# A change to a kernel

A Trainium2 kernel in Tile for eight cores. Each change is traced through the code before it is run; then its result is given, and at the end why.

## The inputs

From the reference program:

~~~python
D_MODEL = 1024
BATCH = 1
SEQ = 256
DEPTH = 2
GRID_W = 64
CTX_LEN = 256
M_HEADS = 4
M_DQK = 128
M_DV = 256
M_CHUNK = 64
M_QK = M_HEADS * M_DQK
M_V = M_HEADS * M_DV
M_GATES = 2 * 2 * M_HEADS
A_HEADS = 8
A_KV_HEADS = 2
A_GROUP = A_HEADS // A_KV_HEADS
A_HD = 128
A_Q = A_HEADS * A_HD
A_KV = A_KV_HEADS * A_HD
Q_BLOCK = 128
ROPE_THETA = 10000.0
C_WIDTH = D_MODEL
CONV_K = 3
D_FF = 4 * D_MODEL
N_MOD = 6
EPS = 1e-6
COL_SIZES = (M_QK, M_QK, M_V, M_V, M_GATES, A_Q, A_KV, A_KV, C_WIDTH, C_WIDTH, C_WIDTH, D_MODEL, D_MODEL, D_MODEL)
IN_COLS = sum(COL_SIZES)
kernel_name = 'hybrid_mlstm_gqa_shortconv_prefix_block'
_drawn_inputs = setup_float32
def setup_float32(seed: int = 0) -> dict:
    key = jax.random.key(0)
    ks = jax.random.split(key, 24)
    nrm = jax.random.normal
    f32 = jnp.float32
    ib = 0.1 * nrm(ks[8], (DEPTH, 2, 1, M_HEADS), f32)
    fb = 3.0 + jnp.linspace(0.0, 3.0, M_HEADS, dtype=f32)[None, None, None, :] + 0.1 * nrm(ks[9], (DEPTH, 2, 1, M_HEADS), f32)
    return {
        'x': nrm(ks[0], (BATCH, SEQ, D_MODEL), f32),
        'c': nrm(ks[1], (BATCH, D_MODEL), f32),
        'ctx': nrm(ks[2], (BATCH, CTX_LEN, D_MODEL), f32),
        'c_ctx': nrm(ks[3], (D_MODEL,), f32),
        'w_ada': nrm(ks[4], (DEPTH, D_MODEL, N_MOD * D_MODEL), f32) * (0.5 * D_MODEL ** -0.5),
        'b_ada': 0.02 * nrm(ks[5], (DEPTH, N_MOD * D_MODEL), f32),
        'norm1': 1.0 + 0.05 * nrm(ks[6], (DEPTH, D_MODEL), f32),
        'norm2': 1.0 + 0.05 * nrm(ks[7], (DEPTH, D_MODEL), f32),
        'w_in': nrm(ks[10], (DEPTH, D_MODEL, IN_COLS), f32) * D_MODEL ** -0.5,
        'mlstm_gate_b': jnp.concatenate([ib, fb], axis=2),
        'mlstm_norm': 1.0 + 0.05 * nrm(ks[11], (DEPTH, M_V), f32),
        'q_norm': 1.0 + 0.05 * nrm(ks[12], (DEPTH, A_HD), f32),
        'k_norm': 1.0 + 0.05 * nrm(ks[13], (DEPTH, A_HD), f32),
        'conv_w': nrm(ks[14], (DEPTH, CONV_K, C_WIDTH), f32) * CONV_K ** -0.5,
        'w_proj_m': nrm(ks[15], (DEPTH, M_V, D_MODEL), f32) * M_V ** -0.5,
        'w_proj_a': nrm(ks[16], (DEPTH, A_Q, D_MODEL), f32) * A_Q ** -0.5,
        'w_proj_c': nrm(ks[17], (DEPTH, C_WIDTH, D_MODEL), f32) * C_WIDTH ** -0.5,
        'w_out': nrm(ks[18], (DEPTH, D_MODEL, D_MODEL), f32) * D_MODEL ** -0.5,
        'w_up': nrm(ks[19], (DEPTH, D_MODEL, D_FF), f32) * D_MODEL ** -0.5,
        'w_down': nrm(ks[20], (DEPTH, D_FF, D_MODEL), f32) * D_FF ** -0.5,
        'final_norm': 1.0 + 0.05 * nrm(ks[21], (D_MODEL,), f32),
    }
def setup_float32(seed=0):
    import zlib
    import numpy as np
    out = dict(_drawn_inputs(seed))
    spreads = {}
    factors = {'mlstm_norm': 8.0, 'q_norm': 8.0, 'k_norm': 8.0}
    for name, (base, spread) in spreads.items():
        noise = np.random.default_rng([zlib.crc32(name.encode()), seed]).standard_normal(out[name].shape)
        drawn = base * np.exp(spread * noise) if base else spread * noise
        out[name] = __import__('jax').numpy.asarray(drawn.astype(out[name].dtype))
    for name, factor in factors.items():
        out[name] = (out[name] * factor).astype(out[name].dtype)
    return out
def setup_inputs():
    return {k: jnp.asarray(v).astype(jnp.bfloat16) for k, v in setup_float32(0).items()}
~~~

## The kernel

This version passes the check below. Parts that the changes do not touch are left out, as marked.

~~~python
import numpy as np
import concourse.bass as bass
from concourse import mybir
BF = mybir.dt.bfloat16
F32 = mybir.dt.float32
AF = mybir.ActivationFunctionType
OP = mybir.AluOpType
AX = mybir.AxisListType
EPS = 1e-6
COL = dict(mq=0, mk=512, mv=1024, mo=2048, mg=3072, aq=3088, ak=4112, av=4368,
           u=4624, gb=5648, gc=6672, ga=7696, gB=8720, gC=9744)
GROUPS = [list(range(8))]
NEG = -1.0e30
def input_shard_spec():
    return {}
def _tables():
    pos = np.arange(256)
    inv = 10000.0 ** (-np.arange(32, dtype=np.float32) / 32.0)
    ang = np.stack([pos // 64, pos % 64], -1).astype(np.float32)[:, :, None] * inv.astype(np.float32)
    cs, sn = np.cos(ang), np.sin(ang)
    cosf = np.stack([cs, cs], 2).reshape(256, 128)
    sinf = np.stack([-sn, sn], 2).reshape(256, 128)
# ... lines 23 to 35 left out
def kernel(tc, ins, outs):
    K(tc, ins, outs).run()
class K:
    def __init__(self, tc, ins, outs):
        self.tc, self.ins, self.outs, self.nc = tc, ins, outs, tc.nc
        self.last_mm = {}
    def mm(self, out, lhsT, rhs, start, stop, key):
        tc, nc = self.tc, self.nc
        i = nc.tensor.matmul(out, lhsT, rhs, start=start, stop=stop)
        self._chain(i, key)
        return i
    def tr(self, out, in_, ident, key):
        i = self.nc.tensor.transpose(out, in_, ident)
        self._chain(i, key)
        return i
    def _chain(self, i, key):
        k = id(key)
        if k in self.last_mm and not getattr(self, "ordered", False):
            self.tc.add_manual_dep(i.ins, self.last_mm[k][0].ins.name, mybir.DependencyInfo(
                mybir.DependencyClass.NoSync, mybir.DependencyReason.DATA), reason="bank order")
        self.last_mm[k] = (i, key)
    def psum(self, dt=F32):
        self.np_ = getattr(self, "np_", 0) + 1
        n = 512 if dt == F32 else 1024
        return self.pp.tile([128, n], dt, name=f"ps{self.np_}", tag="ps")
    def warm(self, n):
        p = self.psum()
        for _ in range(n):
            self.mm(p[:], self.ones[:], self.ones[:].unsqueeze(1).to_broadcast([128, 4, 128]), True, True, p)
    def sb(self, shape, dt, name, tag=None, bufs=None):
        kw = {}
        if bufs:
            kw["bufs"] = bufs
        return self.pool.tile(shape, dt, name=name, tag=tag or name, **kw)
    def keep(self, shape, dt, name):
        d = self.__dict__.setdefault("kept", {})
        if name not in d:
            d[name] = self.sb(shape, dt, name)
        return d[name]
    def rsqrt(self, ms, name):
        y = self.sb(list(ms.shape), F32, name + "y", tag="nwy", bufs=2)
        self.nc.gpsimd.tensor_scalar(y[:], ms, EPS, None, op0=OP.add)
        self.nc.gpsimd.tensor_tensor(y[:], y[:], self.mhalf[:].to_broadcast(list(ms.shape)), op=OP.pow)
        return y
    def rsqrt_act(self, src, shape, scale, name):
        x = self.sb(shape, F32, name + "l", tag="lnx", bufs=2)
        y = self.sb(shape, F32, name + "e", tag="lny", bufs=2)
        self.nc.scalar.activation(x[:], src, AF.Sqrt, bias=self.eps[:, 0:1], scale=scale)
        self.nc.vector.reciprocal(y[:], x[:])
        return y
    def act_table(self, f, dep=None):
        d = self.sb([128, 1], F32, "tdum", bufs=2)
        self.nc.scalar.activation(d[:], self.eps[:] if dep is None else dep, f, scale=0.0, bias=self.eps[:, 0:1])
    def run(self):
        tc, nc, ins = self.tc, self.nc, self.ins
        self.pid = pid = nc.partition_id()
        self.head = pid // 2
        self.half = pid % 2
        with tc.tile_pool(name="sb", bufs=1) as self.pool, \
                tc.tile_pool(name="w", bufs=1) as self.wp, \
                tc.tile_pool(name="ps", bufs=8, space=bass.MemoryType.PSUM) as self.pp:
            self.body()
    def after(self, inst, dep):
        self.tc.add_manual_dep(inst.ins, dep.ins.name, mybir.DependencyInfo(
            mybir.DependencyClass.Sync, mybir.DependencyReason.DATA), reason="DMA queue order")
    def ld(self, out, in_, gate=None):
        i = self.nc.sync.dma_start(out=out, in_=in_)
        if gate is not None:
            self.after(i, gate)
        return i
    def load_win(self, l, names, gate=None):
        nc, ins, wp, pid = self.nc, self.ins, self.wp, self.pid
        w = ins["w_in"]
        W = self.W
        def src(c0, off, n):
            return w[l, :, bass.ds(off + c0, n)].rearrange("(k p) c -> p k c", p=128)
        for nm in names:
            n = dict(mg=16, mv=256, mo=256, at=384).get(nm, 128)
            W[nm] = wp.tile([128, 8, n], BF, name=f"w{nm}{l}", tag="w" + nm)
# ... lines 115 to 124 left out
    def load_post(self, l, names, gate=None):
        nc, ins, wp, pid = self.nc, self.ins, self.wp, self.pid
        W = self.W
        for nm in names:
            if nm[0] == "p":
                W[nm] = wp.tile([128, 8, 128], BF, name=f"w{nm}{l}", tag="w" + nm)
                src = ins["w_proj_" + nm[1]][l, :, bass.ds(pid * 128, 128)].rearrange("(k p) c -> p k c", p=128)
            elif nm == "out":
                W[nm] = wp.tile([128, 8, 1024], BF, name=f"wout{l}", tag="wout")
# ... lines 134 to 136 left out
            elif nm == "up":
                W[nm] = wp.tile([128, 8, 512], BF, name=f"wup{l}", tag="wup")
                src = ins["w_up"][l, :, bass.ds(pid * 512, 512)].rearrange("(k p) c -> p k c", p=128)
            else:
                W[nm] = wp.tile([128, 4, 1024], BF, name=f"wdown{l}", tag="wdown")
                src = ins["w_down"][l, bass.ds(pid * 512, 512), :].rearrange("(j p) c -> p j c", p=128)
            self.ld(W[nm][:], src, gate)
    def load_ada(self, l, c0, n, parts, gate=None):
        o = 0
        for t in parts:
            m = t.shape[2]
            self.ld(t, self.ins["w_ada"][l, :, bass.ds(self.pid * n + (c0 + o), m)].rearrange("(k p) c -> p k c", p=128), gate)
            o += m
    def mods(self, parts, bias, dst):
        n = sum(t.shape[2] for t in parts) // 128
        pm = self.psum()
# ... lines 153 to 162 left out
    def body(self):
        tc, nc, ins, pid = self.tc, self.nc, self.ins, self.pid
        sb, psum = self.sb, self.psum
        from concourse.masks import make_identity
        q, g = nc.sync, nc.gpsimd
        self.W = {}
        ENG = mybir.EngineType
# ... lines 170 to 172 left out
        adaA = self.wp.tile([128, 8, 256], BF, name="adaA", tag="wmo")
# ... lines 174 to 181 left out
        self.modB0 = sb([128, 8, 4, 2], F32, "modB0")
# ... lines 183 to 193 left out
        with tc.manual_schedule(engines={ENG.PE, ENG.Activation, ENG.DVE, ENG.SP, ENG.Pool}):
# ... lines 195 to 208 left out
            with tc.collective(replica_groups=GROUPS, shared_outs=[self.modA[:]], sems=1) as cc:
# ... lines 210 to 233 left out
                for i in range(4):
                    s, j = divmod(i, 2)
                    if j == 0:
                        jk = sb([128, 1024], BF, "jk", tag="xo")
                        nc.scalar.activation(jk[:], xin[s][:, j, :], AF.Square, accum_out=hs[:, i:i + 1])
                    else:
# ... lines 240 to 246 left out
                D = sb([128, 2, 4, 128], BF, "D", tag="GS")
# ... lines 248 to 255 left out
            for k in range(8):
# ... lines 257 to 260 left out
                px.append(p)
            self.load_win(0, ("mg", "mk"), mA)
            self.load_win(0, ("mq", "mv"))
            q.dma_start(out=rows[16:20, :], in_=ins["b_ada"][0, bass.ds(pid * 512 + 2048, 512)].rearrange("(k p) -> k p", p=128))
            q.dma_start(out=rows[20:26, :], in_=ins["b_ada"][1, bass.ds(pid * 768, 768)].rearrange("(k p) -> k p", p=128))
            q.dma_start(out=rows[26:34, :], in_=ins["norm1"][1].rearrange("(k p) -> k p", p=128))
            self.load_win(0, ("at", "u"))
            q.dma_start(out=rows[34:50, :], in_=ins["norm2"][:, :].rearrange("l (k p) -> (l k) p", p=128))
            q.dma_start(out=rows[50:58, :], in_=ins["final_norm"][:].rearrange("(k p) -> k p", p=128))
            q.dma_start(out=rows[58:64, :], in_=ins["conv_w"][:, :, bass.ds(pid * 128, 128)].rearrange("l k p -> (l k) p"))
            self.load_win(0, ("gc", "gb", "mo"))
            q.dma_start(out=mgain_b[:], in_=ins["mlstm_norm"][:, bass.ds(self.head * 256, 256)].partition_broadcast(128))
            q.dma_start(out=xrow[0:32, :], in_=ins["x"][0, bass.ds(pid * 32, 32), :])
            q.dma_start(out=xrow[32:64, :], in_=ins["ctx"][0, bass.ds(pid * 32, 32), :])
            self.load_win(0, ("gC", "gB", "ga"))
        self.sel = sb([128, 2], F32, "sel")
# ... lines 277 to 288 left out
        G = sb([128, 8, 2], F32, "G00")
        nc.vector.scalar_tensor_tensor(G[:], sc1, 1.0, colA[:, 8:16].unsqueeze(2).to_broadcast([128, 8, 2]), op0=OP.add, op1=OP.mult)
        sh = self.modcol(0, 0)
        B0 = {}
        for s in range(2):
            B0["xn1_%d" % s] = sb([128, 8, 256], BF, f"xn1_{s}_0", tag=f"X{s}")
        for k in range(8):
            nc.scalar.activation(B0["xn1_1"][:, k, :], px[k][:, 256:512], AF.Identity, bias=sh[:, k, 1:2], scale=G[:, k, 1:2])
            nc.vector.tensor_scalar(B0["xn1_0"][:, k, :], px[k][:, 0:256], G[:, k, 0:1], sh[:, k, 0:1], op0=OP.mult, op1=OP.add)
        self.gb = sb([128, 2], F32, "gb")
        self.ngb = sb([128, 2], F32, "ngb")
# ... lines 300 to 303 left out
        def late_setup():
            pt2 = psum(BF)
            self.tr(pt2[:, 0:128], rows[:], ident[:], pt2)
            self.cols = cols = sb([128, 128], F32, "cols")
            nc.vector.tensor_copy(cols[:, 18:28], pt2[:, 16:26])
            nc.vector.tensor_copy(cols[:, 36:44], pt2[:, 26:34])
            nc.vector.tensor_copy(cols[:, 44:74], pt2[:, 34:64])
            pxt = psum(BF)
            for k in range(8):
                self.tr(pxt[:, k * 64:(k + 1) * 64], xrow[:, k * 128:(k + 1) * 128], ident[0:64, 0:64], pxt)
            self.xres = [sb([128, 8, 32], F32, f"xres{s}") for s in range(2)]
            for s in range(2):
                nc.vector.tensor_copy(self.xres[s][:], pxt[:, 0:512].rearrange("p (k s t) -> p k s t", k=8, s=2)[:, :, s, :])
        self.late_setup = late_setup
        with tc.manual_schedule(engines={ENG.PE, ENG.Pool}):
            self.ordered = True
            for nm in ("yc", "ya", "ym"):
                B0[nm] = sb([128, 8, 512], BF, f"{nm}0", tag=nm)
            adaB = self.wp.tile([128, 8, 512], BF, name="adaB", tag="wup")
            self.load_ada(0, 2048, 512, [adaB[:]])
            with tc.collective(replica_groups=GROUPS, shared_outs=[B0[nm][:] for nm in ("yc", "ya", "ym")] + [self.modB0[:]], sems=4) as cc:
                self.cc, self.sem_i = cc, 0
                W1 = {}
                def swap(f):
                    W0, self.W = self.W, W1
                    f()
                    self.W = W0
                def late():
                    late_setup()
                    self.load_post(0, ("out",), self.last_tm)
                def modb0():
                    self.mods([adaB[:]], self.cols[:, 18:22], self.modB0)
                    self.make_G(0, 1)
                    self.load_post(0, ("up",))
                    swap(lambda: self.load_win(1, ("u", "gc")))
                self.load_post(0, ("pc", "pa", "pm"))
                for _ in self.mixers(0, B0, {"late": late, "mod": modb0}):
                    pass
        with tc.manual_schedule(engines={ENG.PE, ENG.Pool, ENG.DVE, ENG.Activation}):
            B0.update(C0 := self.ybufs(0))
            B1 = {"xn1_%d" % s: sb([128, 8, 256], BF, f"xn1_{s}_1", tag=f"X{s}") for s in range(2)}
            with tc.collective(replica_groups=GROUPS, shared_outs=[t[:] for t in C0.values()] + [t[:] for t in B1.values()] + [self.modB1[:]], sems=11) as cc:
                self.cc, self.sem_i = cc, 0
                self.act_table(AF.Sqrt, self.th[:, 2, 0:1])
                shift_rows, s1, s2, sq2, stat2, up, down, fin = self.post(0, B0)
                xn = [None, None]
                th = self.last_th
                s1()
                swap(lambda: self.load_win(1, ("at",), (th, th, self.last_mb)))
                shift_rows(0)
                s2(0)
# ... lines 355 to 362 left out
                ada1 = [self.wp.tile([128, 8, c], BF, name=f"ada1{t}", tag=t) for t, c in (("wmo", 256), ("wgC", 128), ("wgB", 128), ("wga", 128), ("wmq", 128))]
                parts = [t[:] for t in ada1]
                self.load_ada(1, 0, 768, parts, self.last_r2)
                up(0, (1,))
                self.gains(1)
                up(1, (0,))
                down(0)
                swap(lambda: self.load_win(1, ("gb",), self.last_snd))
                up(1, (1,))
                self.mods(parts, self.cols[:, 22:28], self.modB1)
                swap(lambda: self.load_win(1, ("mg", "mk"), self.last))
                self.W, Wp = W1, self.W
                self.load_post(1, ("pc",), self.last)
# ... lines 376 to 379 left out
                def n0():
                    self.norm_ag(0, xn[0], 1, 0, 32, B1["xn1_0"])
                down(1, {1: n0})
                self.warm(3)
                swap(lambda: self.load_win(1, ("mq", "mv", "mo"), self.last_snd))
                swap(lambda: self.load_post(1, ("pa",), self.last_snd))
                def ctx():
                    xn[1] = fin(1)
                    self.norm_ag_a(1, xn[1], 1, 0, 32)
                def ctx2():
                    self.norm_ag_b(1, 1, 0, 32, B1["xn1_1"])
                    g.tensor_copy(self.spad[:, :, 0:65:64], self.modcol(1, 3))
# ... lines 392 to 394 left out
                next(l1)
            for nm in ("yc", "ya", "ym"):
                B1[nm] = sb([128, 8, 256], BF, f"{nm}1", tag=nm)
            with tc.collective(replica_groups=GROUPS, shared_outs=[B1[nm][:] for nm in ("yc", "ya", "ym")], sems=3) as cc:
                self.cc, self.sem_i = cc, 0
                next(l1, None)
            B1.update(C1 := self.ybufs(1))
            with tc.collective(replica_groups=GROUPS, shared_outs=[t[:] for t in C1.values()], sems=8) as cc:
                self.cc, self.sem_i = cc, 0
                self.act_table(AF.Sqrt, self.th[:, 2, 0:1])
                shift_rows, s1, s2, sq2, stat2, up, down, fin = self.post(1, B1)
# ... lines 406 to 415 left out
                for s in range(2):
                    xf[s] = fin(s)
            fin = [sb([128, 8, 128], BF, f"fin{s}", tag=("yc", "ya")[s]) for s in range(2)]
            rr = [sb([128, 8, 16], F32, f"rr{s}") for s in range(2)]
            with tc.collective(replica_groups=GROUPS, shared_outs=[f[:] for f in fin + rr], sems=4) as cc:
                self.cc, self.sem_i = cc, 0
                for s in range(2):
                    xb = sb([128, 8, 16], BF, "fxb", tag="nxb32", bufs=2)
# ... lines 424 to 434 left out
                            self.mm(pr[:, 0:1], rr[s][0:1].rearrange("p r t -> p (r t)"), self.onef[0:1, :], True, True, pr)
                    rc = sb([128, 1], F32, "rc", bufs=2)
                    nc.vector.tensor_copy(rc[:], pr[:, 0:1])
                    fs = sb([128, 1024], BF, f"fs{s}", tag=f"X{s}")
                    nc.scalar.activation(fs[:, 0:384], pf[0][:, 0:384], AF.Copy, scale=rc[:])
                    nc.vector.tensor_scalar(fs[:, 384:1024], pf[1][:, 0:640], rc[:], None, op0=OP.mult)
                    ov = self.outs[0][0, :, :].rearrange("(r q t) f -> q r t f", r=8, q=2, t=16)
                    nc.sync.dma_start(out=ov[s], in_=fs[:])
    def ybufs(self, l):
        sb = self.sb
        T = 256 if l == 0 else 128
        B = {}
        for s in range(2):
            B["ma%d" % s] = sb([128, 8, T // 8], BF, f"ma{s}_{l}", tag=f"ma{s}")
            B["sr%d" % s] = sb([128, 8, T // 8], BF, f"sr{s}_{l}", tag=f"sr{s}")
            B["xn2_%d" % s] = sb([128, 8, T], BF, f"xn2_{s}_{l}", tag=("P", "rSI")[s])
            B["rb%d" % s] = sb([128, 8, 8, T // 8], BF, f"rb{s}_{l}", tag=("xo", "rQ")[s])
        return B
    def bcast(self, dst, src, pat, kind="repeat"):
        return self.bcast_ap(dst[:], dst, src, pat, kind)
    def bcast_ap(self, dst_ap, dst, src, pat, kind="repeat"):
        cc = self.cc
        s = cc.sems[self.sem_i]
        self.sem_i += 1
        inc = cc.remote_dma_broadcast_einops(dst_ap, src, remote_sem=s, **{kind: pat})
        cc.wait_inc(s, inc, acquire=[dst_ap])
    def modcol(self, l, j):
        if l == 0 and j < 2:
            t, o = self.modA, j * 8
        elif l == 0:
            t, o = self.modB0, (j - 2) * 8
        else:
            t, o = self.modB1, j * 8
        return t[:].rearrange("p r u s -> p (r u) s")[:, o:o + 8, :]
    def make_G(self, l, which):
        j = 0 if which == 0 else 3
        g0 = (28 if which == 0 else 44) + l * 8
        G = self.sb([128, 8, 2], F32, f"G{l}{which}")
        gc = self.cols[:, g0:g0 + 8].unsqueeze(2).to_broadcast([128, 8, 2])
        if l == 0:
            self.nc.vector.scalar_tensor_tensor(G[:], self.modcol(l, j + 1), 1.0, gc, op0=OP.add, op1=OP.mult)
        else:
            self.nc.gpsimd.tensor_scalar(G[:], self.modcol(l, j + 1), 1.0, None, op0=OP.add)
            self.nc.gpsimd.tensor_tensor(G[:], G[:], gc, op=OP.mult)
        self.G[l, which] = G
    def square(self, x, t):
        sq = self.sb([128, 8, 32], BF, "sq", bufs=2)
        self.nc.scalar.activation(sq[:, :, 0:t], x[:], AF.Square)
        return sq
    def sumsq(self, sq, t):
        ps = self.psum()
        for k in range(8):
            self.mm(ps[:, 0:t], self.ones[:], sq[:, k, 0:t], k == 0, k == 7, ps)
        return ps
    def stat(self, x, t):
        return self.rsqrt_act(self.sumsq(self.square(x, t), t)[:, 0:t], [128, t], 1.0 / 1024, "st")
    def norm_ag(self, s, x, l, which, t, dst, ms=None):
        self.norm_ag_a(s, x, l, which, t)
        self.norm_ag_b(s, l, which, t, dst)
    def norm_ag_a(self, s, x, l, which, t):
        xg = self.sb([128, 8, 32], F32, "nxg", tag="mg0", bufs=2)
        self.nc.gpsimd.tensor_tensor(xg[:, :, 0:t], x[:], self.G[l, which][:, :, s:s + 1].to_broadcast([128, 8, t]), op=OP.mult)
        self.ng = xg, self.square(x, t)
    def norm_ag_b(self, ms, l, which, t, dst):
        nc, sb = self.nc, self.sb
        bc = lambda ap: ap[:, :, ms:ms + 1].to_broadcast([128, 8, t])
        xg, sq = self.ng
        r = self.rsqrt_act(self.sumsq(sq, t)[:, 0:t], [128, t], 1.0 / 1024, "st")
        nc.vector.tensor_tensor(xg[:, :, 0:t], xg[:, :, 0:t], r[:].unsqueeze(1).to_broadcast([128, 8, t]), op=OP.mult)
        xb = sb([128, 8, t], BF, "nxb", tag=f"nxb{t}", bufs=2)
        self.last_xn = nc.vector.tensor_tensor(xb[:], xg[:, :, 0:t], bc(self.modcol(l, 0 if which == 0 else 3)), op=OP.add)
        self.bcast_ap(dst[:].rearrange("p k (r t) -> p k r t", r=8), dst, xb[:], "R p k t -> S p k R t")
    def gains(self, l):
        sb, g = self.sb, self.nc.gpsimd
        self.GC = GC = sb([128, 2, 2, 128], F32, "GC")
        self.GS = GS = sb([128, 2, 2, 128], F32, "GS")
        qg = self.qkg[:, l, :, :]
        for i in range(2):
            g.tensor_tensor(GC[:, i], self.rope[:, i, 0, :].unsqueeze(1).to_broadcast([128, 2, 128]), qg, op=OP.mult)
        qgv = qg.rearrange("p j (a h f) -> p (j a) h f", a=2, h=2)
        for i in range(2):
            for h in range(2):
                sv = self.rope[:, i, 1, :].rearrange("p (a h f) -> p a h f", a=2, h=2)[:, :, h, :]
                for j in range(2):
                    g.tensor_tensor(GS[:, i, j].rearrange("p (a h f) -> p a h f", a=2, h=2)[:, :, h, :], sv, qgv[:, 2 * j:2 * j + 2, 1 - h, :], op=OP.mult)
    def mixers(self, l, B, hooks):
        nc, tc, sb, psum, W, mm = self.nc, self.tc, self.sb, self.psum, self.W, self.mm
        full = l == 0
        ns = 2 if full else 1
        n = ns * 256
        xl, xc = B["xn1_0"], B["xn1_1"]
        seg = (xc, xl)
        v, a_, g = nc.vector, nc.scalar, nc.gpsimd
        v2 = lambda ap: ap.rearrange("p (s t) -> p s t", s=2)
        st = {}
        xo = sb([128, 8, 2, 128], BF, f"xo{l}", tag="xo")
        SI = sb([128, 2, 512], F32, f"rSI{l}", tag="rSI")
        SP, IT = SI[:, 0, :], SI[:, 1, :]
        kT = sb([128, 512], BF, "kT")
        qT = sb([128, 2, 128], BF, "qT")
        VA = self.keep([128, 4, 257], BF, "VA")
        wgx = self.keep([128, 8, 128], BF, "wgx")
        ssq = sb([128, 8], F32, "ssq")
        if l == 0:
            v.memset(wgx[:], 0.0)
            g.memset(VA[:, :, 256:257], 1.0)
        g.memset(SI[:], 0.0)
        if not full:
            g.memset(ssq[:], 1.0)
        def own():
            self.last_xo = v.tensor_copy(xo[:, :, 0, :], xl[:, :, bass.ds(self.half * 128, 128)])
            if full:
                v.tensor_copy(xo[:, :, 1, :], xc[:, :, bass.ds(self.half * 128, 128)])
        def gate_w():
            wv = W["mg"][:].rearrange("p k (d t h) -> p k t d h", d=2, t=2)
            v.tensor_copy(wgx[:].rearrange("p k (t d m) -> p k t d m", t=2, d=2)[:, :, :, :, 0:1], wv[:, :, :, :, bass.ds(self.head, 1)])
        def gates(i):
            pg = st["pg", i] = psum()
            for k in range(8):
                mm(pg[:, 0:256], wgx[:, k, :], seg[i][:, k, :], k == 0, k == 7, pg)
        def gates_f(*segs):
            for i in segs:
                pg, o = st["pg", i], i * 256
                self.last_sp = a_.activation(SP[0:1, o:o + 256], pg[64:65, 0:256], AF.Softplus, bias=self.ngb[64:65, l:l + 1], scale=-1.0)
                a_.activation(SP[32:33, o:o + 256], pg[96:97, 0:256][:, ::-1], AF.Softplus, bias=self.ngb[96:97, l:l + 1], scale=-1.0)
        def gates_i(*segs):
            for i in segs:
                pg, o = st["pg", i], i * 256
                a_.activation(IT[0:1, o:o + 256], pg[0:1, 0:256], AF.Identity, bias=self.gb[0:1, l:l + 1])
                a_.activation(IT[32:33, o:o + 256], pg[32:33, 0:256][:, ::-1], AF.Identity, bias=self.gb[32:33, l:l + 1])
        def chain():
            self.act_table(AF.Exp, SP[:, 0:1])
            with tc.high_priority():
                NB = sb([128, 512], F32, "rNB")
                v.tensor_tensor_scan(NB[:], self.onef[:].to_broadcast([128, 512]), SP[:], 0.0, op0=OP.mult, op1=OP.add)
                A = sb([128, 512], F32, "rA")
                v.tensor_tensor(A[:], IT[:], NB[:], op=OP.add)
            Q = sb([128, 2, 512], F32, f"rQ{l}", tag="rQ")
            with tc.high_priority():
                TA = self.TA
                a_.copy(TA[0:1, :], A[0:1, :])
                a_.copy(v2(TA[32:33, :]), v2(A[32:33, :])[:, :, ::-1])
                g.tensor_tensor(TA[64:65, :], A[0:1, :], TA[0:1, :], op=OP.subtract)
                g.tensor_tensor(v2(TA[96:97, :]), v2(A[32:33, :])[:, :, ::-1], v2(TA[32:33, :]), op=OP.subtract)
                v.tensor_tensor_scan(Q[:, 0, :], A[:], A[:], 0.0, op0=OP.max, op1=OP.max)
            OWN = self.keep([128, 2, 2, 128], F32, "rOWN")
            if l == 0:
                g.memset(OWN[:], 0.0)
            def pick(e, q):
                q4 = Q[:, q, :].rearrange("p (s t) -> p s t", s=2)
                e.tensor_copy(OWN[0:1, q], q4[0:1, :, bass.ds(self.half * 128, 128)])
                e.tensor_copy(OWN[32:33, q, :, ::-1], q4[32:33, :, bass.ds((1 - self.half) * 128, 128)])
            with tc.high_priority():
                pick(v, 0)
                tm = self.TM[:].rearrange("p s t -> p (s t)")
                ow = OWN[:, 0].rearrange("p s t -> p (s t)")
                v.tensor_copy(tm[0:33, :], ow[0:33, :])
                self.last_tm = v.tensor_tensor(tm[64:97, :], ow[0:33, :], tm[0:33, :], op=OP.subtract)
            v.tensor_tensor(Q[:, 1, :], NB[:], Q[:, 0, :], op=OP.subtract)
            pick(v, 1)
            st.update(OWN=OWN)
        def split_rows(c0):
            A, TA, c1 = st["A"], self.TA, c0 + 256
            a_.copy(TA[0:1, c0:c1], A[0:1, c0:c1])
            self.last_ta = a_.copy(TA[32:33, c0:c1], A[32:33, c0:c1][:, ::-1])
            g.tensor_tensor(TA[64:65, c0:c1], A[0:1, c0:c1], TA[0:1, c0:c1], op=OP.subtract)
            g.tensor_tensor(TA[96:97, c0:c1], A[32:33, c0:c1][:, ::-1], TA[32:33, c0:c1], op=OP.subtract)
        def chain_lat():
            NB = st["NB"] = sb([128, 512], F32, "rNB")
            A = st["A"] = sb([128, 512], F32, "rA")
            Q = sb([128, 2, 512], F32, "rQ1", tag="rQ")
            OWN = st["OWN"] = self.keep([128, 2, 2, 128], F32, "rOWN")
# ... lines 607 to 610 left out
            for q, src in ((0, Q[:, 0, 256:512]), (1, NB[:, 256:512])):
                v.tensor_copy(OWN[0:1, q, 1, :], src[0:1, bass.ds(self.half * 128, 128)])
                v.tensor_copy(OWN[32:33, q, 1, ::-1], src[32:33, bass.ds((1 - self.half) * 128, 128)])
            split_rows(256)
        def chain_ctx():
            NB, A, OWN = st["NB"], st["A"], st["OWN"]
            r = slice(0, 33)
            mc = sb([128, 2], F32, "mc")
            v.tensor_tensor_scan(NB[r, 0:256], self.onef[r].to_broadcast([33, 256]), SP[r, 0:256], 0.0, op0=OP.mult, op1=OP.add)
            v.tensor_scalar(mc[r, 1:2], NB[r, 255:256], -1.0, None, op0=OP.mult)
            v.scalar_tensor_tensor(A[r, 0:256], NB[r, 0:256], NB[r, 255:256], IT[r, 0:256], op0=OP.subtract, op1=OP.add)
            v.tensor_reduce(mc[r, 0:1], A[r, 0:256], axis=AX.X, op=OP.max)
            split_rows(0)
            v.tensor_scalar(OWN[r, 0, 1, :], OWN[r, 0, 1, :], mc[r, 0:1], mc[r, 1:2], op0=OP.max, op1=OP.max)
            v.tensor_copy(self.TM[r, 1, :], OWN[r, 0, 1, :])
            self.last_tm = v.tensor_tensor(self.TM[64:97, 1, :], OWN[r, 0, 1, :], self.TM[r, 1, :], op=OP.subtract)
            v.tensor_tensor(OWN[r, 1, 1, :], OWN[r, 1, 1, :], OWN[r, 0, 1, :], op=OP.subtract)
        def mk(i):
            pk = psum()
            for k in range(8):
                mm(pk[:, 0:256], W["mk"][:, k, :], seg[i][:, k, :], k == 0, k == 7, pk)
            a_.copy(kT[:, i * 256:(i + 1) * 256], pk[:, 0:256])
        def mq():
            pq = psum()
            for k in range(8):
                mm(pq[:, 0:128 * ns], W["mq"][:, k, :], xo[:, k, 0:ns, :], k == 0, k == 7, pq)
            a_.activation(qT[:, 0:ns, :], pq[:, 0:128 * ns].rearrange("p (s t) -> p s t", t=128), AF.Copy, scale=128.0 ** -0.5)
        def mv(i):
            pv = psum()
            for j in range(2):
                for k in range(8):
                    mm(pv[:, j * 256:(j + 1) * 256], seg[i][:, k, j * 128:(j + 1) * 128], W["mv"][:, k, :], k == 0, k == 7, pv)
            a_.copy(VA[:, 2 * i:2 * i + 2, 0:256], pv[:].rearrange("p (j c) -> p j c", j=2))
        QK = sb([128, 4, 2, 128], BF, "QK")
        vA = sb([128, 4, 128], BF, "vA")
        qkT = sb([128, 2, 4, 128], BF, "qkT")
        def at(s):
            at_mm(s)
            at_sq(s)
            at_va(s)
            at_r(s)
            at_xn(s)
        def at_mm(s, js=(0, 1)):
            c0 = 0 if (full or s == 0) else 128
            pa = st.setdefault(("at", s), ([], c0))[0]
            for j in js:
                p = psum()
                for k in range(8):
                    mm(p[:, c0:384], (xl, xc)[s][:, k, j * 128:(j + 1) * 128], W["at"][:, k, c0:384], k == 0, k == 7, p)
                pa.append(p)
        def at_sq(s, js=(0, 1)):
            pa, c0 = st["at", s]
            junk = sb([128, 128], F32, "junk")
            for j in js:
                i, p = 2 * s + j, pa[j]
                if c0 == 0:
                    a_.activation(junk[:], p[:, 0:128], AF.Square, scale=128.0 ** -0.5, accum_out=ssq[:, 2 * i:2 * i + 1])
                a_.activation(junk[:], p[:, 128:256], AF.Square, scale=128.0 ** -0.5, accum_out=ssq[:, 2 * i + 1:2 * i + 2])
        def at_r(s):
            h = st["at", s][1] // 128
            st["ra", s] = self.rsqrt(ssq[:, 4 * s + h:4 * s + 4:1 + h], "ra")
        def at_va(s):
            for j in range(2):
                a_.copy(vA[:, 2 * s + j, :], st["at", s][0][j][:, 256:384])
        def at_xn(s):
            pa, c0 = st["at", s]
            ra = st["ra", s]
            qg = self.qkg[:, l, :, :]
            if s == 0:
                XN = st["XN"] = sb([128, 2, 2, 128], F32, "XN")
# ... lines 681 to 687 left out
        def rope():
            XN = st["XN"]
            XA = sb([128, 2, 2, 128], F32, "XA")
            XB = sb([128, 2, 2, 128], F32, "XB")
            f = lambda ap: ap.rearrange("p a b (x h f) -> p (a b x) h f", x=2, h=2)
            g.tensor_tensor(f(XB[:])[:, :, 0, :], f(XN[:])[:, :, 1, :], f(self.GS[:])[:, :, 0, :], op=OP.mult)
            v.tensor_tensor(XA[:], XN[:], self.GC[:], op=OP.mult)
            v.tensor_tensor(f(XB[:])[:, :, 1, :], f(XN[:])[:, :, 0, :], f(self.GS[:])[:, :, 1, :], op=OP.mult)
            v.tensor_tensor(QK[:, 0:2], XA[:], XB[:], op=OP.add)
        def at_t():
            pt = psum(BF)
            for i in range(4):
                for j in range(2):
                    if j == 0 and not full and i >= 2:
                        continue
                    self.tr(pt[:, (j * 4 + i) * 128:(j * 4 + i + 1) * 128], QK[:, i, j, :], self.ident[:], pt)
            nq = 4 if full else 2
            v.tensor_copy(qkT[:, 0, 0:nq, :], pt[:, 0:128 * nq].rearrange("p (i t) -> p i t", t=128))
            a_.copy(qkT[:, 1], pt[:, 512:1024].rearrange("p (i t) -> p i t", t=128))
        def conv_mm(mid=None):
            pgc, pu, pgb = psum(), psum(), psum()
            sv2 = lambda p: p[:, 0:n].rearrange("p (s t) -> p s t", t=256)
            gcs = sb([128, 2, 256], F32, "gcs")
            for nm, p in (("gc", pgc), ("u", pu), ("gb", pgb)):
                if mid and nm == "gb":
                    mid()
                for i in range(ns):
                    for k in range(8):
                        mm(p[:, i * 256:(i + 1) * 256], W[nm][:, k, :], (xl, xc)[i][:, k, :], k == 0, k == 7, p)
                if nm == "gc":
                    a_.copy(gcs[:, 0:ns, :], sv2(pgc))
            cu = self.keep([128, 2, 258], F32, "cu")
            if l == 0:
                g.memset(cu[:], 0.0)
            v.tensor_tensor(cu[:, 0:ns, 1:257], sv2(pu), gcs[:, 0:ns, :], op=OP.mult)
            if mid:
                hooks["ctx2"]()
            cw = lambda kk: self.cols[:, 68 + 3 * l + kk:69 + 3 * l + kk]
            ct = sb([128, 2, 256], F32, "ctmp")
            a_.activation(ct[:, 0:ns, :], cu[:, 0:ns, 1:257], AF.Copy, scale=cw(1))
            v.scalar_tensor_tensor(ct[:, 0:ns, :], cu[:, 0:ns, 0:256], cw(0), ct[:, 0:ns, :], op0=OP.mult, op1=OP.add)
            v.scalar_tensor_tensor(ct[:, 0:ns, :], cu[:, 0:ns, 2:258], cw(2), ct[:, 0:ns, :], op0=OP.mult, op1=OP.add)
            yc = sb([128, 512], BF, "yc_s")
            v.tensor_tensor(yc[:, 0:n].rearrange("p (s t) -> p s t", t=256), ct[:, 0:ns, :], sv2(pgb), op=OP.mult)
            st["yc"] = yc
        def conv_out():
            self.bcast(B["yc"], st["yc"][:, 0:n], "R p f -> S p R f")
        sc = 128.0 ** -0.5
        P = sb([128, 4, 512], BF, f"P{l}", tag="P")
        mx = sb([128, 4], F32, "mx")
        den = sb([128, 4], F32, "den")
        def scores(*tiles):
            scores_a(*tiles)
            scores_b(*tiles)
# ... lines 742 to 756 left out
        def scores_b(*tiles):
            for i in tiles:
                pv_, nk = sp[i]
                v.reciprocal(den[:, i:i + 1], den[:, i:i + 1])
                v.tensor_scalar(P[:, i, 0:nk], P[:, i, 0:nk], den[:, i:i + 1], None, op0=OP.mult)
        PT = sb([128, 4, 256], BF, "PT")
# ... lines 763 to 777 left out
        def pv_mm():
            py = psum()
            for kt in range(4):
                mm(py[:, 0:256], vA[:, kt, :], PT[:, kt, :], kt == 0, kt == 3, py)
            if full:
                for kt in range(2):
                    mm(py[:, 256:512], vA[:, 2 + kt, :], PTc[:, kt, :], kt == 0, kt == 1, py)
            ya = sb([128, 512], BF, "ya_s")
            a_.copy(ya[:, 0:n], py[:, 0:n])
            self.bcast(B["ya"], ya[:, 0:n], "R p f -> S p R f")
        og = sb([128, 2, 256], F32, "og")
        def mo():
            po = psum()
            for i in range(ns):
                for k in range(8):
                    mm(po[:, i * 256:(i + 1) * 256], xo[:, k, i, :], W["mo"][:, k, :], k == 0, k == 7, po)
            a_.activation(og[:, 0:ns, :], po[:, 0:n].rearrange("p (s t) -> p s t", t=256), AF.Tanh, scale=0.5)
            g.tensor_scalar(og[:, 0:ns, :], og[:, 0:ns, :], 0.5, 0.5, op0=OP.mult, op1=OP.add)
            g.tensor_tensor(og[:, 0:ns, :], og[:, 0:ns, :], self.mgain[:, l:l + 1, :].to_broadcast([128, ns, 256]), op=OP.mult)
        flo = sb([128, 2, 2], F32, "flo")
        def columns():
            pc = psum()
            OWN = st["OWN"]
            for i in range(ns):
                mm(pc[:, i * 2:i * 2 + 2], OWN[:, 1, 1 - i, :], self.sel[:], True, True, pc)
            a_.activation(flo[:, :, 0:ns], pc[:, 0:2 * ns].rearrange("p (s d) -> p d s", d=2), AF.Exp)
        def s_mm():
            pS = psum()
            if full:
                pS2 = psum()
                mm(pS[:, 0:256], kT[:, 0:128], qT[:, ::-1, :], True, True, pS)
                mm(pS[:, 256:512], kT[:, 128:256], qT[:], True, True, pS)
                mm(pS2[:, 0:128], kT[:, 256:384], qT[:, 0, :], True, True, pS2)
                mm(pS2[:, 128:256], kT[:, 384:512], qT[:, 0, :], True, True, pS2)
                st["S"] = ((pS, 512), (pS2, 256))
            else:
                for i in range(4):
                    mm(pS[:, i * 128:(i + 1) * 128], kT[:, i * 128:(i + 1) * 128], qT[:, 0, :], True, True, pS)
                st["S"] = ((pS, 512),)
        E = [sb([128, 768], BF, f"E{d}") for d in range(2)]
        def weights(d, prod=True):
            TA, TM = self.TA, self.TM
            on = self.nsel[:, d, :]
            pR = psum()
            def blk(p, c0, w, i):
                mm(p[:, c0:c0 + w], TA[:, i * 128:(i + 1) * 128], self.selb[:, d:d + 1].to_broadcast([128, w]), False, False, p)
            if full:
                mm(pR[:, 0:256], on, TM[:], True, False, pR)
                blk(pR, 0, 256, 0)
                mm(pR[:, 0:128], self.ident[:], self.mask[:, d, 0, :], False, True, pR)
                mm(pR[:, 256:512], on, TM[:, ::-1, :], True, False, pR)
                blk(pR, 256, 256, 1)
                mm(pR[:, 384:512], self.ident[:], self.mask[:, d, 1, :], False, True, pR)
                pR2 = psum()
                mm(pR2[:, 0:256], on, TM[:, 1:2, :].to_broadcast([128, 2, 128]), True, False, pR2)
                blk(pR2, 0, 128, 2)
                blk(pR2, 128, 128, 3)
                mm(pR2[:, 0:256], self.ident[:], self.mask[:, d, :, :], False, True, pR2)
                R = (pR, pR2)
            else:
                mm(pR[:], on, TM[:, 1:2, :].to_broadcast([128, 4, 128]), True, False, pR)
                for i in range(4):
                    blk(pR, i * 128, 128, i)
                mm(pR[:, 256:512], self.ident[:], self.mask[:, d, :, :], False, True, pR)
                R = (pR,)
            c = 0
            for (S, w), p in zip(st["S"], R):
                a_.activation(E[d][:, c:c + w], p[:, 0:w], AF.Exp)
                c += w
            if prod:
                weighted(d)
        def weighted(d):
            c = 0
            for S, w in st["S"]:
                v.tensor_tensor(E[d][:, c:c + w], S[:, 0:w], E[d][:, c:c + w], op=OP.mult)
                c += w
        dn = sb([128, 2, 2], F32, "dn")
        HM = sb([128, 2, 256], F32, "HM")
        hs = sb([128, 2], F32, "hs")
        YM = sb([128, 2, 256], BF, "YM")
        num = {}
        def num_mm(d, s):
            p = psum()
            if s == 0:
                bl = ((128, 0), (256, 1), (512, 2), (640, 3)) if full else ((0, 0), (128, 1), (256, 2), (384, 3))
            else:
                bl = ((0, 0), (384, 1))
            for b, (c0, i) in enumerate(bl):
                mm(p[:, 0:257], E[d][:, c0:c0 + 128], VA[:, i, :], b == 0, b == len(bl) - 1, p)
            num[d, s] = p
        def combine():
# ... lines 869 to 885 left out
        def combine_y():
            rh = st["rh"]
            for s in range(ns):
                v.scalar_tensor_tensor(YM[:, s, :], HM[:, s, :], rh[:, s:s + 1], og[:, s, :], op0=OP.mult, op1=OP.mult)
        def ym_out():
            pt = psum(BF)
            for s in range(ns):
                for dv in range(2):
                    c0 = (dv * ns + s) * 128
                    self.tr(pt[:, c0:c0 + 128], YM[:, s, dv * 128:(dv + 1) * 128], self.ident[:], pt)
            yms = sb([128, 512], BF, "ym_s")
            self.last_ym = a_.copy(yms[:, 0:n], pt[:, 0:n])
            self.bcast(B["ym"], yms[:, 0:n], "R p f -> S p R f")
        self.th = sb([128, 3, 512], F32, "th")
        def branch(b):
            nm = ("gC", "gB", "ga")[b]
            p = psum()
            for i in range(ns):
                for k in range(8):
                    mm(p[:, i * 256:(i + 1) * 256], W[nm][:, k, :], (xl, xc)[i][:, k, :], k == 0, k == 7, p)
            self.last_th = a_.activation(self.th[:, b, 0:n], p[:, 0:n], AF.Tanh, scale=0.5)
        hook = lambda nm: hooks.get(nm, lambda: None)()
        if full:
            gate_w()
            gates(0), gates(1)
            gates_f(0, 1)
            gates_i(0, 1)
            own()
            chain()
            self.gains(0)
            mk(0), mk(1), mq()
            mv(0), mv(1)
            at(0)
            rope()
            s_mm(), weights(0), weights(1), columns()
            at(1)
            hook("late")
            conv_mm(), conv_out()
            hook("mod")
            at_t()
            num_mm(0, 0), num_mm(1, 0)
            num_mm(0, 1), num_mm(1, 1)
            scores(0, 1)
            mo()
            scores(2, 3)
            combine()
            combine_y()
            branch(0)
            p_t()
            pv_mm()
            ym_out()
            branch(1)
            branch(2)
        else:
            own()
            gate_w()
            conv_mm(hooks["ctx"])
# ... lines 943 to 945 left out
            gates_i(1)
            mk(1)
            mq()
            chain_lat()
            at_mm(0, (0,))
# ... lines 951 to 968 left out
            at_va(1)
            mk(0)
            mv(1)
            at_xn(0)
            rope()
            at_xn(1)
            s_mm()
            weights(0, False), weights(1, False)
            weighted(0)
            at_t()
            mv(0)
            weighted(1)
            columns()
            scores_a(0, 1)
            num_mm(0, 0), num_mm(1, 0)
# ... lines 984 to 994 left out
    def post(self, l, B):
        nc, sb, psum, W, mm = self.nc, self.sb, self.psum, self.W, self.mm
        v, a_, g = nc.vector, nc.scalar, nc.gpsimd
        full = l == 0
        T = 256 if full else 128
        t = T // 8
        def cols(ap, s):
            if full:
                return ap[:, s * 256:(s + 1) * 256]
            return ap.rearrange("p (r q t) -> p r q t", r=8, q=2)[:, :, s, :]
        def ymk(s, h, dv):
            if full:
                y = B["ym"][:].rearrange("p r (v s t) -> p r v s t", v=2, s=2)
                return y[:, 2 * h:2 * h + 2, dv, s, :]
            y = B["ym"][:].rearrange("p r (v a q t) -> p r v a q t", v=2, a=4, q=2)
            return y[:, 2 * h:2 * h + 2, dv, :, s, :]
# ... lines 1011 to 1041 left out
        def prep(gate):
            i = g.tensor_tensor(gG[:], self.modcol(l, 2), self.G[l, 1][:], op=OP.mult)
            self.after(i, gate)
            if full:
                g.tensor_copy(spad[:, :, 0:65:64], self.modcol(l, 3))
            for s in range(2):
                xG[s] = sb([128, 8, t], F32, f"xG{s}", tag=("rNB", "rA")[s])
                g.tensor_tensor(xG[s][:], xold(s), bc(self.G[l, 1][:], s), op=OP.mult)
        def shift_rows(h):
            p = psum()
            for k in range(8):
                mm(p[0:65, 0:256], spad[:, k, :], W["up"][:, k, h * 256:(h + 1) * 256], k == 0, k == 7, p)
            a_.copy(brow[0:65, h * 256:(h + 1) * 256], p[0:65, 0:256])
        def stage1():
            proj(0, 0)
            proj(1, 0)
            if not full:
                shift_rows(0)
            proj(0, 1)
            prep(self.last_mg)
            proj(1, 1)
            if not full:
                shift_rows(1)
            proj(0, 2)
            proj(1, 2)
# ... lines 1067 to 1082 left out
        def sq2(s):
            sqs[s] = self.square(newx[s], t)
        def stat2(s):
            ps = self.sumsq(sqs[s], t)
            sr = sb([128, t], BF, "srow", bufs=2)
            a_.activation(sr[:], ps[:, 0:t], AF.Sqrt, bias=self.eps[:, 0:1], scale=1.0 / 1024)
            self.bcast(B["sr%d" % s], sr[:], "R p t -> S p R t")
            y = sb([128, t], F32, "r2", bufs=2)
            v.tensor_scalar(y[:], ps[:, 0:t], 1.0 / 1024, EPS, op0=OP.mult, op1=OP.add)
            self.last_r2 = v.reciprocal(y[:], y[:])
            gr[s] = grt[:, s]
            g.tensor_tensor(gr[s], y[:].unsqueeze(1).to_broadcast([128, 8, t]), bc(self.modcol(l, 5), s), op=OP.mult)
        hh = {}
        def up(s, half=(0, 1)):
            if 0 in half:
                hh[s] = sb([128, 4, 256], BF, f"hh{s}", tag=("XA", "XB")[s])
# ... lines 1099 to 1112 left out
        def down(s, mid=None):
            self.partial(s, lambda ct: [(W["down"][:, j, ct * 128:(ct + 1) * 128], hh[s][:, j, 0:T]) for j in range(4)], B["rb%d" % s], T, mid)
        def fin(s):
            p = psum()
            r = B["rb%d" % s]
            for k in range(8):
                mm(p[:, 0:T], self.ident[:], r[:, k].rearrange("p c t -> p (c t)"), k == 0, k == 7, p)
            xn = sb([128, 8, t], F32, f"xf{s}_{l}", tag=f"xres{s}")
            v.tensor_tensor(xn[:], p[:, 0:T].rearrange("p (c t) -> p c t", c=8), gr[s], op=OP.mult)
            v.tensor_tensor(xn[:], xn[:], newx[s][:], op=OP.add)
            return xn
        return shift_rows, stage1, stage2, sq2, stat2, up, down, fin
    def partial(self, s, f, dst, T, mid=None):
        nc, sb, psum, mm = self.nc, self.sb, self.psum, self.mm
# ... lines 1127 to 1141 left out
~~~

## The check

Each version is built for the chip and then run in the instruction-level simulator with its race detector on. The run must end, and the outputs must be finite and agree with the reference within bounds. A version can fail by a data race, a semaphore race, a deadlock, NaN or inf, wrong values, a read of memory that it has not written, or a refusal by the build. The simulator fills memory that was never written with NaN and refuses most reads of bytes that still belong to an earlier tile. Tile gives a tile its slot at its first write; tiles of one tag take their slots in the order in which the code first writes them, while other ready work may be reordered; a deadlock over slots is found when the kernel is built.

## Change 1, to the kernel above

~~~diff
--- before.py
+++ after.py
@@ -1,6 +1,7 @@
 import numpy as np
 import concourse.bass as bass
 from concourse import mybir
+from concourse.replica_groups import get_cc_xor_peer_info
 BF = mybir.dt.bfloat16
 F32 = mybir.dt.float32
 AF = mybir.ActivationFunctionType
@@ -319,9 +320,12 @@
             self.ordered = True
             for nm in ("yc", "ya", "ym"):
                 B0[nm] = sb([128, 8, 512], BF, f"{nm}0", tag=nm)
+            kT = self.keep([128, 512], BF, "kT")
+            VA = self.keep([128, 4, 257], BF, "VA")
+            g.memset(VA[:, :, 256:257], 1.0)
             adaB = self.wp.tile([128, 8, 512], BF, name="adaB", tag="wup")
             self.load_ada(0, 2048, 512, [adaB[:]])
-            with tc.collective(replica_groups=GROUPS, shared_outs=[B0[nm][:] for nm in ("yc", "ya", "ym")] + [self.modB0[:]], sems=4) as cc:
+            with tc.collective(replica_groups=GROUPS, shared_outs=[B0[nm][:] for nm in ("yc", "ya", "ym")] + [self.modB0[:], kT[:], VA[:]], sems=5) as cc:
                 self.cc, self.sem_i = cc, 0
                 W1 = {}
                 def swap(f):
@@ -450,6 +454,23 @@
             B["xn2_%d" % s] = sb([128, 8, T], BF, f"xn2_{s}_{l}", tag=("P", "rSI")[s])
             B["rb%d" % s] = sb([128, 8, 8, T // 8], BF, f"rb{s}_{l}", tag=("xo", "rQ")[s])
         return B
+    def pair_send(self, parts, acquire):
+        cc = self.cc
+        sem = cc.sems[self.sem_i]
+        self.sem_i += 1
+        inc = 0
+        for arm in self.tc.SwitchCoreId([mybir.EngineType.Pool], n=256):
+            to = get_cc_xor_peer_info(arm.logical, 1, node_id_4=arm.node_id_4)
+            aps = parts(arm.logical % 2)
+            eng = [e for e in range(16) if to.peer_dma_mask >> e & 1]
+            width = [ap.shape[-1] for ap in aps]
+            cut = [len(eng) * sum(width[:i]) // sum(width) for i in range(len(aps) + 1)]
+            cc.remote_dma_fused([bass.RemoteDMATransfer(
+                dma_engine_mask=sum(1 << e for e in eng[cut[i]:cut[i + 1]]), srcs=[ap],
+                dsts=[bass.Dst(ap, rid=to.peer_routing_id, pnc=to.peer_pid, write_sem=sem.sem)],
+                alu_op=bass.HOSTGEN_ALU_COPY) for i, ap in enumerate(aps)])
+            inc = len(eng)
+        cc.wait_inc(sem, inc, acquire=acquire)
     def bcast(self, dst, src, pat, kind="repeat"):
         return self.bcast_ap(dst[:], dst, src, pat, kind)
     def bcast_ap(self, dst_ap, dst, src, pat, kind="repeat"):
@@ -530,14 +551,13 @@
         xo = sb([128, 8, 2, 128], BF, f"xo{l}", tag="xo")
         SI = sb([128, 2, 512], F32, f"rSI{l}", tag="rSI")
         SP, IT = SI[:, 0, :], SI[:, 1, :]
-        kT = sb([128, 512], BF, "kT")
+        kT = self.keep([128, 512], BF, "kT")
         qT = sb([128, 2, 128], BF, "qT")
         VA = self.keep([128, 4, 257], BF, "VA")
         wgx = self.keep([128, 8, 128], BF, "wgx")
         ssq = sb([128, 8], F32, "ssq")
         if l == 0:
             v.memset(wgx[:], 0.0)
-            g.memset(VA[:, :, 256:257], 1.0)
         g.memset(SI[:], 0.0)
         if not full:
             g.memset(ssq[:], 1.0)
@@ -630,6 +650,23 @@
             for k in range(8):
                 mm(pk[:, 0:256], W["mk"][:, k, :], seg[i][:, k, :], k == 0, k == 7, pk)
             a_.copy(kT[:, i * 256:(i + 1) * 256], pk[:, 0:256])
+        kT4 = kT[:].rearrange("p (s h t) -> p s h t", s=2, h=2)
+        VA4 = VA[:].rearrange("p (s h) c -> p s h c", s=2)
+        def kv_own(*ii):
+            n2 = len(ii)
+            s0 = 1 - ii[-1]
+            pk, pv = psum(), psum()
+            xi = xo[:, :, ii[0]:ii[-1] + 1, :][:, :, ::-1, :] if n2 == 2 else xo[:, :, ii[0]:ii[0] + 1, :]
+            for k in range(8):
+                mm(pk[:, 0:128 * n2], W["mk"][:, k, :], xi[:, k], k == 0, k == 7, pk)
+            for j, i in enumerate(ii[::-1]):
+                for k in range(8):
+                    mm(pv[:, j * 256:(j + 1) * 256], xo[:, k, i, :], W["mv"][:, k, :], k == 0, k == 7, pv)
+            a_.copy(kT[:].rearrange("p (s c) -> p s c", s=2)[:, s0:s0 + n2, bass.ds(self.half * 128, 128)], pk[:, 0:128 * n2].rearrange("p (s t) -> p s t", t=128))
+            a_.copy(VA4[:, s0:s0 + n2, bass.ds(self.half, 1), 0:256],
+                    pv[:, 0:256 * n2].rearrange("p (s h c) -> p s h c", h=1, c=256))
+        def kv_send():
+            self.pair_send(lambda h: [kT4[:, s, h, :] for s in range(2)] + [VA4[:, s, h, 0:256] for s in range(2)], [kT[:], VA[:]])
         def mq():
             pq = psum()
             for k in range(8):
@@ -913,14 +950,15 @@
             own()
             chain()
             self.gains(0)
-            mk(0), mk(1), mq()
-            mv(0), mv(1)
+            kv_own(0, 1)
+            mq()
+            kv_send()
             at(0)
             rope()
-            s_mm(), weights(0), weights(1), columns()
             at(1)
             hook("late")
             conv_mm(), conv_out()
+            s_mm(), weights(0), weights(1), columns()
             hook("mod")
             at_t()
             num_mm(0, 0), num_mm(1, 0)
~~~

### Trace

1. The hunks, in order.
   - Import: `get_cc_xor_peer_info`.
   - Before the layer-0 mixer collective: `kT` (tag kT, [128,512]) and `VA` (tag VA, [128,4,257]) are created by `keep`, and the ones column of `VA` is set on Pool. `shared_outs` gains both tiles, and `sems` goes 4 to 5.
   - New `pair_send`: one semaphore, a Pool switch over cores, and one fused remote DMA.
   - `mixers`: `kT` now comes from `keep`, and its own memset of `VA` goes.
   - New `kv_own` and `kv_send`: two PSUM tiles, two ACT copies, four transfers.
   - Layer-0 order: `mk`/`mv` are replaced, and `s_mm`, `weights`, `columns` move behind `conv_out`.

2. Names. Do `mixers(0)` and the collective mean the same tiles? `keep` returns `d[name]` when it exists, so the layer-0 call gets the shared `kT` and `VA`, and layer 1 gets them again. Before, layer 1 took a fresh `kT` in the same single-slot tag; now it rewrites the same tile. Growth of SBUF is nil: same shapes, same tags.

3. Ones column. Is column 256 of `VA` still written before `num_mm` reads `VA[:, i, :]`? The Pool memset precedes the collective. The ACT copy writes `0:256` and the transfers carry `VA4[:, s, h, 0:256]`, so nothing overwrites column 256. The layer-1 `mv` also writes `0:256` only. The column survives both layers.

4. `kv_own(0, 1)` by hand. `n2=2`, `s0=1-1=0`. `xo` index 0 is latent, 1 is context.
   - `xi` reverses that axis, so columns 0:128 of `pk` are context and 128:256 latent. `kT` viewed as `p (s c)` takes s=0 at 0:256 and s=1 at 256:512, which matches the old `seg = (xc, xl)`.
   - `pv`: `ii[::-1]` is (1, 0), so j=0 is context in columns 0:256 and j=1 latent in 256:512. `VA4` s=0 is tiles 0,1 (context), as `mv(0)` wrote them.
   - Half: `own()` copies tokens from `half*128`. The `kT` destination starts at `half*128` in each segment, and the `VA` tile index is `2*s + half`. For half=1: `kT` 128:256 and 384:512, tiles 1 and 3. Correct.

5. Operands. Moving `xi[:, k]` is [128,2,128] with a negative middle step, the form `qT[:, ::-1, :]` already has. The stationary `xo[:, k, i, :]` is [128,128] and the moving `W["mv"]` slice 256 wide. `pk` uses 256 fp32 columns and `pv` 512, one bank each. In `pv` the group j=1 opens only after j=0 finished; the Trainium skill's PSUM page says a first matmul clears written-bits over the bank, not data, so the finished j=0 sums stand. ACT outputs are [128,2,128] and [128,2,1,256], equal to their input shapes, in SBUF.

6. The exchange. For even `arm.logical` the sent APs have h=0, for odd h=1; the destination is the same AP on the peer.
   - Core 4 (head 2, half 0) sends `kT` 0:128 and 256:384 and tiles 0 and 2 to core 5, also head 2. Core 5 sends the other halves back. The union is all 512 columns and four tiles.
   - Does the remote write meet the local ACT copy? Core 4 writes 0:128 and 256:384 locally; the arriving bytes are 128:256, 384:512 and tiles 1,3. These are disjoint.
   - May the peer write early? Both tiles are in `shared_outs`, like `yc`, so the destination belongs to the collective before any send. On layer 0 nothing reads them before the wait.

7. Count. Widths are 128, 128, 256, 256, sum 768. With 16 engines the cuts are 0, 2, 5, 10, 16; with 8, they are 0, 1, 2, 5, 8. No set is empty and the sets partition the mask, so one increment per engine sums to `len(eng)`, the `inc` awaited. The number in `peer_dma_mask` is not printed, nor how a fused transfer of 128 rows divides over 3 or 5 engines; the Trainium skill does not say, and no printed line conflicts with it.

8. Semaphores. Takers in the layer-0 collective: `kv_send` 0, `conv_out` 1, `mods` (body left out, formerly one of the four) 2, `pv_mm` 3, `ym_out` 4. That makes five, equal to `sems=5`. Each is used once, so no other increment can satisfy the wait.

9. Read after arrival. `wait_inc(..., acquire=[kT[:], VA[:]])` covers whole tiles. `s_mm` reads `kT[:, 0:128]` onwards and `num_mm` reads `VA`, both coded after it, so both depend on the acquire. The send reads the local half after the ACT copies, whose dynamic slices fall on the same tiles. Layer 1 rewrites `kT` in `mk` only after this acquire, so the peer's old data cannot land on new data. Completion of the local send's source read is tracked.

10. Deadlock on Pool or PE? Pool order is gains, send, wait, then the `rsqrt` of `at(0)`. The send needs `kv_own` on PE, which needs `xo` from `own()` and weights mk and mv already requested. None of these wait on a later Pool instruction. Both peers send before they wait, so there is no cycle between cores.

11. PSUM pressure after the move. `at(0)` takes two, `at(1)` two, late setup two, convolution three, each drained by ACT or DVE without needing later PE work. Then `s_mm` takes 2, both `weights` 4, `columns` 1: seven at most live together, against eight banks. `pS` and `pS2` are released by `weighted(1)`.

12. Moved block's inputs. `s_mm` needs `qT` (from `mq`, earlier), `weights` needs `TA`, `TM`, `columns` needs `st["OWN"]`; all come from `chain()`. `late` uses `self.last_tm`, also set in `chain()`, and `cols` still exists before `conv_mm`. `num_mm` still follows `weights`. Nothing reads ahead of its writer.

13. Forecast. No fault follows from the printed lines. The riskiest access is the peer's write into `kT` and `VA` beside the local copy; the disjoint halves and `cc.wait_inc(sem, inc, acquire=acquire)` close it. What remains is the unseen engine split of the fused transfer and the assumption that the logical core number has the parity of `pid`. A pass is expected.

Verdict before the run: it passes the check (chance of passing: 77 in 100).

### Result

The version passed the check.

## Why change 1 passed

A near version failed with a data race:

~~~text
concourse.bass_interp.WorkerRaceCondition: Worker process crashed during simulation: 1 (exit code 1), 6 (exit code 1), 7 (exit code 1)
Worker 1 raised bass_rust.RaceCondition: Multi-core race on VA_385: prior op issued by core 0, current op issued by core 1 (detected on core 0)
WRITE(VA_385) without proper synchronization with prior op WRITE(VA_385) which is core 0 Pool instruction #27, but this WRITE is only synchronized with core 0 Pool instructions through #20.
Prior Instruction I-402 :  PL Memset wait:S[DMAHOSTGEN2_88]>=16 out=[dt.bfloat16@VA_385_set+256:[[1028, 128], [257, 4]]] mode=Const constant=16256  update:S[Pool_88]++1 layer=timed_kernel
[cut]
~~~

From that version to this one:

~~~diff
--- before.py
+++ after.py
@@ -323,4 +323,5 @@
             kT = self.keep([128, 512], BF, "kT")
             VA = self.keep([128, 4, 257], BF, "VA")
+            g.memset(VA[:, :, 256:257], 1.0)
             adaB = self.wp.tile([128, 8, 512], BF, name="adaB", tag="wup")
             self.load_ada(0, 2048, 512, [adaB[:]])
@@ -558,5 +559,4 @@
         if l == 0:
             v.memset(wgx[:], 0.0)
-            g.memset(VA[:, :, 256:257], 1.0)
         g.memset(SI[:], 0.0)
         if not full:
@@ -667,5 +667,5 @@
                     pv[:, 0:256 * n2].rearrange("p (s h c) -> p s h c", h=1, c=256))
         def kv_send():
-            self.pair_send(lambda h: [kT4[:, s, h, :] for s in range(2)] + [VA4[:, s, h, :] for s in range(2)], [kT[:], VA[:]])
+            self.pair_send(lambda h: [kT4[:, s, h, :] for s in range(2)] + [VA4[:, s, h, 0:256] for s in range(2)], [kT[:], VA[:]])
         def mq():
             pq = psum()
~~~

The easiest place to break was the ones column of `VA`. In the near version each core ran `g.memset(VA[:, :, 256:257], 1.0)` inside the collective, while its partner sent `VA4[:, s, h, :]`, all 257 columns.

The message shows the result. Core 0's memset, Pool #27, writes `VA_385_set+256` with strides 1028 and 257, which is column 256 of all four tiles. Core 1's write was synchronized with core 0's Pool only through #20. The printed part of the message does not show the current instruction; `kv_send` is the only printed send from one core into another core's `VA`.

This version changes both sides. The memset stands before `tc.collective(...)`, whose `shared_outs` holds `VA[:]` in both versions, and the transfer carries only `0:256`. Whether either edit alone would pass is not run.

The rule comes from the message: a peer's write to shared bytes needs an order after the owner's earlier write to them.

The local ACT copies run inside the collective too, but the halves are disjoint. A core fills tiles `half` and `2 + half` and the peer fills the other two; `kT` splits the same way. Later readers such as `s_mm` and `num_mm` are held by `cc.wait_inc(sem, inc, acquire=acquire)`, which orders only this core's later accesses.

On a chip. No chip run of this version is shown, and a pass in the simulator leaves that open.

The trace in hindsight. The forecast was right. Steps 3 and 6 decided it, but step 3 tested only whether the ones survive, not whether the peer's write is ordered after the memset; step 13 omits that risk. Step 13 also credits `cc.wait_inc` with closing the peer's write beside the local copy; only the disjoint halves do that, since the declaration orders this core's later accesses and not its earlier copy.

Step 6 is false in "nothing reads them before the wait": `pair_send` reads this core's halves as its sources, as step 9 says. Step 10 is false in "Pool order is gains, send, wait": `cc.wait_inc` is a declaration that executes nothing and holds no engine.

The cuts (0, 2, 5, 10, 16 and 0, 1, 2, 5, 8) and five semaphores recount correctly. Step 7's one increment per engine and step 13's core parity were guesses; the pass settles them for the simulator. Steps 8 and 11 partly rest on left-out `mods` and `at_xn`.

To carry over. When a local buffer becomes the target of a peer's direct write, list every local write to it, small constant columns included, and check that each precedes the opening of the collective or comes after the `cc.wait_inc` that acquires the buffer, unless it is like the ACT copies here, which fill halves of their own and leave the peer's halves alone.
